# A change to a kernel

A Trainium2 kernel in raw Bass. Each change is traced through the code before it is run; then its result is given, and at the end why.

## The inputs

From the reference program:

~~~python
D_MODEL = 1024
BATCH = 1
SEQ = 256
DEPTH = 2
CHUNK = 64
D_A = D_MODEL // 2
S5_H = 16
S5_G = D_A // S5_H
S5_P = 64
DT_MIN = 1e-3
DT_MAX = 1e-1
D_B = D_MODEL - D_A
POOL_WINDOWS = (2, 4, 8, 16)
POOL_GROUPS = len(POOL_WINDOWS)
POOL_C = D_B // POOL_GROUPS
SB_HEADS = 16
SB_HEAD_DIM = D_MODEL // SB_HEADS
SB_BLOCK = 128
N_EXPERTS = 16
N_EXPERT_GROUPS = 4
EXPERTS_PER_GROUP = N_EXPERTS // N_EXPERT_GROUPS
TOP_K = 2
D_EXPERT = 512
PLE_DIM = 256
DEEPNORM_ALPHA = (2 * DEPTH) ** 0.25
DEEPNORM_BETA = (8 * DEPTH) ** -0.25
LN_EPS = 1e-5
N_EVEN = (DEPTH + 1) // 2
N_ODD = DEPTH // 2
F32 = jnp.float32
DEPTH_2 = 4
N_MIXERS = 3
N_CONV_LAYERS = (DEPTH_2 + 2) // 3
N_LRU_LAYERS = (DEPTH_2 + 1) // 3
N_MLA_LAYERS = DEPTH_2 // 3
CONV_WIDTH = 3
LRU_WIDTH = 1280
LRU_BLOCKS = 10
LRU_BLOCK_W = LRU_WIDTH // LRU_BLOCKS
LRU_CONV_WIDTH = 4
LRU_C = 8.0
MLA_HEADS = 8
Q_LORA_RANK = 384
KV_LORA_RANK = 256
QK_NOPE_DIM = 128
QK_ROPE_DIM = 64
V_HEAD_DIM = 128
Q_BLOCK = 128
def setup_inputs(seed=0):
    out = dict(first_inputs(seed))
    for name, value in second_inputs(seed + 1).items():
        if name != "x":
            out[name + "_2"] = value
    return out
def setup_inputs(seed=0):
    import zlib
    import numpy as np
    out = dict(_drawn_inputs(seed))
    spreads = {}
    factors = {'s5_lambda_re': 8.0,
     's5_c_im': 2.755,
     'lru_conv_b_2': 8.0,
     'lru_gate_a_b_2': 8.0,
     'lru_gate_x_b_2': 8.0,
     'mla_q_norm_2': 8.0,
     'mla_kv_norm_2': 8.0,
     'mla_qn_norm_2': 8.0,
     'mla_qr_norm_2': 8.0,
     'mla_kn_norm_2': 8.0,
     'mla_kr_norm_2': 8.0}
    for name, (base, spread) in spreads.items():
        noise = np.random.default_rng([zlib.crc32(name.encode()), seed]).standard_normal(out[name].shape)
        drawn = base * np.exp(spread * noise) if base else spread * noise
        out[name] = jnp.asarray(drawn.astype(out[name].dtype))
    for name, factor in factors.items():
        out[name] = (out[name] * factor).astype(out[name].dtype)
    return out
~~~

## The kernel

This version passes the check below. Parts that the changes do not touch are left out, as marked.

~~~python
import math
import concourse.bass as bass
import numpy as np
from concourse import mybir
from contextlib import ExitStack
from itertools import groupby
F32 = mybir.dt.float32
F32R = mybir.dt.float32r
BF16 = mybir.dt.bfloat16
I32 = mybir.dt.int32
ACT = mybir.ActivationFunctionType
ALU = mybir.AluOpType
AX = mybir.AxisListType
D = 1024
T = 256
P = 128
KC = D // P
TT = T // P
# ... lines 19 to 63 left out
    starts, at = [], 0
# ... lines 65 to 70 left out
SIGNALS = {
# ... lines 72 to 77 left out
    "act": ["step", "start hi", "x_hi", "x squared", "rms seed", "seed", "c_hi",
# ... lines 79 to 83 left out
    "dve": ["step", "start lo", "x", "x_lo", "rms variance", "rstd", "rstd copy", "z", "mean", "scaled", "c_lo",
# ... lines 85 to 96 left out
        self.new, self.count, self.last = {}, {}, None
    def __getitem__(self, name):
        return self.semaphores[name]
    def next(self, name, *index, tile=None):
        self.last = name
        self.count[name] = self.count.get(name, 0) + 1
        self.new[(name,) + index] = self.count[name]
        if tile is not None:
            self.new["tile", tile] = (name, self.count[name])
        return 1
    def at(self, name, *index):
        return self.known[(name,) + index] if self.known else 1
# ... lines 109 to 113 left out
def build(nc, dram, columns, stages, known):
    starts, n_tiles = stream_plan(stages)
    ctx = ExitStack()
    with ctx:
        def sb(name, shape, dtype=F32):
            return ctx.enter_context(nc.sbuf_tensor(name, shape, dtype))
        def sem(name):
            return ctx.enter_context(nc.semaphore(name))
# ... lines 122 to 127 left out
        x_hi = sb("x_hi", [P, KC, T], F32R)
        x_lo = sb("x_lo", [P, KC, T], F32R)
# ... lines 130 to 157 left out
        psum = [ctx.enter_context(nc.psum_tensor(f"bank{i}", [P, 2 * T], F32)) for i in range(8)]
        Q, Y = psum[:4], psum[4:]
# ... lines 160 to 173 left out
        pe_did, act_did, dve_did, pool_did = did["pe"], did["act"], did["dve"], did["pool"]
# ... lines 175 to 184 left out
        def column(name, i=0, n=1):
            at = columns[name] + i
            return par[:, at:at + n]
        def pair(ap, i):
            return ap[:, 2 * i:2 * i + 2, :]
        def bank(b):
            return b[:, :].rearrange("p (a t) -> p a t", t=T)
# ... lines 192 to 195 left out
        def tokens(tt):
            return slice(tt * P, (tt + 1) * P)
# ... lines 198 to 211 left out
        def split_hi(act, tiles=2):
            for n in range(act_at.tile, min(act_at.tile + tiles, n_tiles)):
# ... lines 214 to 217 left out
                nc.scalar.activation(w_hi[:, n % RING, :], raw[:, n % RING, :], ACT.Copy).then_inc(hi_done, 1)
                act_at.tile = n + 1
        def split_lo(dve, tiles=2):
            for n in range(dve_at.tile, min(dve_at.tile + tiles, n_tiles)):
                dve.wait_ge(hi_done, n + 1)
                nc.vector.tensor_tensor(w_lo[:, n % RING, :], raw[:, n % RING, :],
                                        w_hi[:, n % RING, :].bitcast(F32), ALU.subtract).then_inc(lo_done, 1)
# ... lines 225 to 248 left out
        def signal_product(last, result, t, b):
# ... lines 250 to 252 left out
            elif tile is not None:
                last.then_inc(pe_did["tile"], pe_did.next("tile", tile=tile))
        def product(pe, n_out, ks, xh, xl, out, fill, ready=None):
            for n in range(n_out):
                for k in range(ks):
# ... lines 258 to 261 left out
                    if k == 0 and n % 2 == 0:
                        before(pe, out(n)[0])
# ... lines 264 to 269 left out
        def number(b):
            return next(i for i, other in enumerate(psum) if other is b)
        def before(pe, b):
            for who, label in drained.pop(number(b), []):
                pe.wait_ge(did[who][label[0]], did[who].at(*label))
        def after(b, *users):
            drained[number(b)] = list(users)
        def kind(st):
            return "raw" if st < len(stages) and stages[st][0] in LN_STAGES else ("rms" if st < len(stages) else "end")
        def gain(st):
            s = stages[st]
            name = "ffn_norm" if s[0] == "ffn" else "mix_norm"
            i = s[1] if s[0] == "ffn" else {"conv0": 0, "lru": 1, "mla": 2, "conv1": 3}[s[0] + "".join(map(str, s[1:]))]
            return name, 8 * i
# ... lines 284 to 289 left out
        def rsqrt_act(act, v, r, label):
            link(act, "act", nc.scalar.activation(r, v, ACT.Ln))
            nc.scalar.activation(r, r, ACT.Exp, scale=-0.5).then_inc(act_did[label[0]], act_did.next(*label))
# ... lines 293 to 305 left out
        def close_pe(pe, st):
            if kind(st + 1) == "end":
                return
            if kind(st + 1) == "raw":
                for tt in range(TT):
                    if stages[st + 1][0] == "moe":
                        ple_pe(pe, st + 1, tt)
                    for q in range(2):
                        b = Q[2 * tt + q]
                        before(pe, b)
                        pe.wait_ge(dve_did["x"], dve_did.at("x", st, tt, q))
                        for c in range(4):
                            last = nc.tensor.transpose(b[:, c * P:(c + 1) * P], x[:, tt, (4 * q + c) * P:(4 * q + c + 1) * P], column("ident", 0, P))
                        last.then_inc(pe_did["x turned"], pe_did.next("x turned", st, tt, q))
                        after(b, ("dve", ("x_lo", st, tt, q)))
# ... lines 321 to 336 stand in the diff
                nc.scalar.preload_act_table_set("natural_log_exp_and_others")
                for tt in range(TT):
                    if tt == 0:
                        split_hi(act, late[0])
                    act.wait_ge(dve_did["mean"], dve_did.at("mean", st, tt))
                    link(act, "act", nc.scalar.activation(hidden_buf[:, 4 * tt:4 * tt + 4, :].rearrange("p a t -> p (a t)"), x[:, tt, :], ACT.Square,
                                                          bias=minus_mean[:, tt:tt + 1], accum_out=row_square[:, tt:tt + 1]))
                    link(act, "act", nc.scalar.activation(ln_rstd[:, tt:tt + 1], row_square[:, tt:tt + 1], ACT.Ln,
                                                          bias=column("ln_eps"), scale=1.0 / D))
                    nc.scalar.activation(ln_rstd[:, tt:tt + 1], ln_rstd[:, tt:tt + 1], ACT.Exp, scale=-0.5).then_inc(
                        act_did["seed"], act_did.next("seed", st, tt))
                    if tt == 0:
# ... lines 349 to 356 stand in the diff
                        act.wait_ge(pe_did["x turned"], pe_did.at("x turned", st, tt, q))
                        nc.scalar.activation(chunks_of(x_hi, tt, q), four(Q[2 * tt + q]), ACT.Copy).then_inc(
                            act_did["x_hi"], act_did.next("x_hi", st, tt, q))
            if nxt == "rms":
                for i in range(4):
# ... lines 362 to 370 stand in the diff
                act.wait_ge(dve_did["x"], dve_did.at("x", st, tt, half))
            nc.scalar.activation(hidden_buf[:, 4 * tt:4 * tt + 4, :].rearrange("p a t -> p (a t)"), x[:, tt, :], ACT.Square,
                                 accum_out=square_sum[:, tt:tt + 1]).then_inc(
                act_did["x squared"], act_did.next("x squared", st, tt))
        def close_dve(dve, st):
            late = LATE_TILES.get(stages[st][0], (0, 0))
            assert dve_at.tile + sum(late) == min(lead_of(st + 1), n_tiles), (st, dve_at.tile)
            if stages[st][0] in LN_STAGES:
                spare = Q if kind(st + 1) == "raw" else Y
                def add_z(tt, half):
                    dve.wait_ge(pe_did["y"], pe_did.at("y", st, tt, half))
                    part = x[:, tt, half_of(half)]
# ... lines 383 to 434 left out
                        dve.wait_ge(pe_did["y"], pe_did.at("y", st, tt, half))
                        part = x[:, tt, half_of(half)]
                        nc.vector.tensor_tensor(part, part, Y[2 * tt + half][:, :], ALU.add).then_inc(
                            dve_did["x"], dve_did.next("x", st, tt, half))
            nxt = kind(st + 1)
            if nxt == "end":
                return
            if nxt == "raw":
                for tt in range(TT):
                    for q in range(2):
                        dve.wait_ge(act_did["x_hi"], act_did.at("x_hi", st, tt, q))
                        nc.vector.tensor_tensor(chunks_of(x_lo, tt, q), four(Q[2 * tt + q]), chunks_of(x_hi, tt, q).bitcast(F32), ALU.subtract).then_inc(
# ... lines 447 to 459 stand in the diff
                    act_did["x_hi"], act_did.next("x_hi", -1, i))
        def first_x_dve(dve):
            for i in range(4):
                dve.wait_ge(act_did["x_hi"], act_did.at("x_hi", -1, i))
                nc.vector.tensor_tensor(pair(x_lo, i), pair(x_first, i), pair(x_hi, i).bitcast(F32), ALU.subtract).then_inc(
                    dve_did["x_lo"], dve_did.next("x_lo", -1, i))
        def four(b):
            return b[:, :].rearrange("p (c t) -> p c t", t=P)
        def chunks_of(ap, tt, q):
            return ap[:, 4 * q:4 * q + 4, tokens(tt)]
        def input_ready(pe, st, tiles=range(TT)):
            def ready(k):
                if st and kind(st) == "raw":
# ... lines 473 to 478 stand in the diff
        def rms_act(act, st):
            nc.scalar.preload_act_table_set("natural_log_exp_and_others")
            act.wait_ge(dve_did["rms variance"], dve_did.at("rms variance", st))
            rsqrt_act(act, mean_square, rstd_tok, ("rms seed", st))
        def rms_dve(dve, st):
            dve.wait_ge(act_did["x squared"], act_did.at("x squared", st - 1, TT - 1))
            nc.vector.tensor_scalar(mean_square, square_sum, 1.0 / D, NORM_EPS, ALU.mult, ALU.add).then_inc(
                dve_did["rms variance"], dve_did.next("rms variance", st))
            dve.wait_ge(act_did["rms seed"], act_did.at("rms seed", st))
            newton_dve(dve, mean_square, rstd_tok, newton_tok, ("rstd", st))
        def spread_pe(pe, st, b):
            before(pe, b)
            pe.wait_ge(dve_did["rstd"], dve_did.at("rstd", st))
            for tt in range(TT):
                last = nc.tensor.matmul(b[:, tokens(tt)], rstd_tok[:, tt:tt + 1].to_broadcast([P, P]), column("ident", 0, P),
# ... lines 494 to 501 left out
        def ffn_pe(pe, st):
# ... lines 503 to 510 left out
            def up(u, part, banks, label):
                for first in (4 * part, 4 * part + 2):
                    n = take_tile()
                    for tt in range(TT):
                        if first == 0:
                            before(pe, banks[tt])
                        for j in range(SLABS_PER_TILE):
# ... lines 518 to 520 left out
                            mm = three_by_token(banks[tt][:, :], x_hi[:, k, tokens(tt)], x_lo[:, k, tokens(tt)],
# ... lines 522 to 525 left out
                        elif tile is not None:
                            mm.then_inc(pe_did["tile"], pe_did.next("tile", tile=tile))
            def turn_h(u):
                for b in H3:
                    before(pe, b)
                pairs = widths[u] // (2 * P)
                for tt in range(TT):
                    pe.wait_ge(dve_did["h"], dve_did.at("h", st, u, tt))
                    for j in range(pairs):
                        for c in (2 * j, 2 * j + 1):
                            mm = nc.tensor.transpose(bank(H3[j])[:, c % 2, tokens(tt)], hidden[:, tt, c * P:(c + 1) * P], column("ident", 0, P))
# ... lines 537 to 540 left out
            def down(u, part):
                chunks_ = widths[u] // P
                for c in (2 * part, 2 * part + 1):
                    n = take_tile()
                    pe.wait_ge(dve_did["h_lo"], dve_did.at("h_lo", st, u, part))
                    for tt in range(TT):
                        for half in range(2):
                            b = Y[2 * tt + half]
                            if u == 0:
                                before(pe, b)
                            final = u == last_unit and c == chunks_ - 1
                            mm = three_by_token(b[:, :], h_hi[:, c, tokens(tt)], h_lo[:, c, tokens(tt)],
# ... lines 553 to 556 left out
                            elif end:
# ... lines 558 to 584 left out
        def ffn_act(act, st):
            widths = unit_widths()
            def silu(u, tt):
# ... lines 588 to 593 left out
                nc.scalar.activation(gate_act[:, tt, 0:n], H1[tt][:, 0:n], ACT.Silu, scale=rstd_tok[:, tt:tt + 1]).then_inc(
                    act_did["silu"], act_did.next("silu", st, u, tt))
            def round_h(u):
                for j in range(widths[u] // (2 * P)):
# ... lines 598 to 601 left out
                    nc.scalar.activation(pair(h_hi, j), bank(H3[j]), ACT.Copy).then_inc(
# ... lines 603 to 608 left out
            for u, width in enumerate(widths):
# ... lines 610 to 621 left out
                elif u:
# ... lines 623 to 630 left out
        def ffn_dve(dve, st):
# ... lines 632 to 644 left out
            def rest_of_h(u):
                for j in range(widths[u] // (2 * P)):
                    dve.wait_ge(act_did["h_hi"], act_did.at("h_hi", st, u, j))
                    nc.vector.tensor_tensor(pair(h_lo, j), bank(H3[j]), pair(h_hi, j).bitcast(F32), ALU.subtract).then_inc(
# ... lines 649 to 678 left out
        def ple_pe(pe, st, half):
            li = stages[st][1]
            assert pe_at.block == (starts[st] + half) * BLOCKS_PER_TILE
            for n in (starts[st] + half,):
# ... lines 683 to 685 left out
                for tt in range(TT):
                    b = Y[2 * tt + half]
                    before(pe, b)
                    for k in range(2):
                        c = 2 * li + k
                        mm = three_by_token(b[:, :], p_hi[:, c, tokens(tt)], p_lo[:, c, tokens(tt)], slab_of(n, SLAB * k), k == 0, k == 1)
                    mm.then_inc(pe_did["ple"], pe_did.next("ple", st, tt, half, tile=n if tt == TT - 1 else None))
                    after(b, ("dve", ("ple part", st, tt, half)))
        def moe_pe(pe, st):
            logits = Q[0][:, 0:2 * TT * N_EXPERTS].rearrange("p (t j e) -> p t j e", t=TT, j=2)
            before(pe, Q[0])
            pe.wait_ge(dve_did["start lo"], dve_did.at("start lo", "router"))
            for tt in range(TT):
                for k in range(KC):
                    input_ready(pe, st, [tt])(k)
                    nc.tensor.matmul(logits[:, tt, :, :], x_hi[:, k, tokens(tt)], rw[:, k, :, :], start=k == 0, stop=False, skip_group_check=True)
                    last = nc.tensor.matmul(logits[:, tt, 0, :], x_lo[:, k, tokens(tt)], rw[:, k, 0, :], start=False, stop=k == KC - 1,
# ... lines 703 to 705 left out
            for half in range(2):
                for part in range(4):
# ... lines 708 to 710 left out
                    for tt in range(TT):
                        b = Q[2 * (1 - half) + tt]
                        before(pe, b)
                        for j in range(SLABS_PER_TILE):
                            k = SLABS_PER_TILE * part + j
                            mm = three_by_token(b[:, :], x_hi[:, k, tokens(tt)], x_lo[:, k, tokens(tt)], slab_of(n, SLAB * j), k == 0, k == KC - 1)
# ... lines 717 to 720 left out
                        elif tile is not None:
# ... lines 722 to 725 left out
        def moe_act(act, st):
            def tanh_of_gate(half):
                for tt in range(TT):
                    act.wait_ge(pe_did["ple gate"], pe_did.at("ple gate", st, half, tt))
                    nc.scalar.activation(ple_tanh[:, tt, half_of(half)], Q[2 * (1 - half) + tt][:, :], ACT.Tanh, scale=0.5).then_inc(
# ... lines 731 to 733 left out
            nc.scalar.activation(routing[:, 0:32], routing[:, 480:512], ACT.Tanh, scale=0.5).then_inc(
                act_did["router tanh"], act_did.next("router tanh", st))
            split_hi(act)
            for tt in range(TT):
                nc.scalar.activation(x_rows_hi[:, tt, :], x[:, tt, :], ACT.Copy).then_inc(act_did["x_hi"], act_did.next("x_hi", st, "rows", tt))
# ... lines 739 to 742 left out
            for i in range(3):
                act.wait_ge(pe_did["gathered"], pe_did.at("gathered", st, "turned", i))
                n = min(2, SLOT_TILES - 2 * i)
                nc.scalar.activation(slots_turned[:, 2 * i:2 * i + n, :], bank(Q[(2, 3, 1)[i]])[:, 0:n, :], ACT.Copy).then_inc(
                    act_did["xg_hi"], act_did.next("xg_hi", st, "turned", i))
            split_hi(act)
            for i in range(4):
                act.wait_ge(pe_did["gathered"], pe_did.at("gathered", st, i))
                nc.scalar.activation(pair(x_hi, i), bank(Q[i]), ACT.Copy).then_inc(act_did["xg_hi"], act_did.next("xg_hi", st, i))
            for k in range(KC):
                act.wait_ge(pe_did["gathered"], pe_did.at("gathered", st, 4 + k))
                nc.scalar.activation(xg_hi[:, k, :], Q[k % 4][:, 0:REST], ACT.Copy).then_inc(act_did["xg_hi"], act_did.next("xg_hi", st, 4 + k))
        def ranks_pe(pe, st):
            hot = routing[:, 384:392].rearrange("p (t g) -> p t g", t=TT)
            out = Q[0][:, 0:3 * GROUPS].rearrange("p (r g) -> p r g", r=3)
            before(pe, Q[0])
# ... lines 759 to 767 left out
        def gather_pe(pe, st):
            before(pe, Q[0])
# ... lines 770 to 778 left out
            for i in range(3):
                before(pe, Q[(2, 3, 1)[i]])
                for j in range(2 * i, min(2 * i + 2, SLOT_TILES)):
                    for tt in range(TT):
                        last = nc.tensor.transpose(bank(Q[(2, 3, 1)[i]])[:, j % 2, tokens(tt)], slots[:, tt, j * P:(j + 1) * P], column("ident", 0, P))
                last.then_inc(pe_did["gathered"], pe_did.next("gathered", st, "turned", i))
                after(Q[(2, 3, 1)[i]], ("act", ("xg_hi", st, "turned", i)))
            for i in range(4):
                before(pe, Q[i])
                for c in (2 * i, 2 * i + 1):
                    for tt in range(TT):
                        if i == 0:
                            pe.wait_ge(dve_did["x_lo"], dve_did.at("x_lo", st, "rows", tt))
# ... lines 792 to 797 left out
            for k in range(KC):
                b = Q[k % 4]
                before(pe, b)
# ... lines 801 to 806 left out
        def router_act(act):
            nc.scalar.activation(rw[:, :, 0, :], column("router_w", 0, KC * N_EXPERTS).rearrange("p (k e) -> p k e", e=N_EXPERTS), ACT.Copy).then_inc(
                act_did["start hi"], act_did.next("start hi", "router"))
        def router_dve(dve):
            dve.wait_ge(act_did["start hi"], act_did.at("start hi", "router"))
            nc.vector.tensor_tensor(rw[:, :, 1, :], column("router_w", 0, KC * N_EXPERTS).rearrange("p (k e) -> p k e", e=N_EXPERTS),
                                    rw[:, :, 0, :].bitcast(F32), ALU.subtract).then_inc(dve_did["start lo"], dve_did.next("start lo", "router"))
# ... lines 814 to 826 left out
        def moe_dve(dve, st):
# ... lines 828 to 836 left out
            for tt in range(TT):
                dve.wait_ge(act_did["x_hi"], act_did.at("x_hi", st, "rows", tt))
                nc.vector.tensor_tensor(x_rows_lo[:, tt, :], x[:, tt, :], x_rows_hi[:, tt, :].bitcast(F32), ALU.subtract).then_inc(
                    dve_did["x_lo"], dve_did.next("x_lo", st, "rows", tt))
# ... lines 841 to 844 left out
            for i in range(4):
                dve.wait_ge(act_did["xg_hi"], act_did.at("xg_hi", st, i))
                nc.vector.tensor_tensor(pair(x_lo, i), bank(Q[i]), pair(x_hi, i).bitcast(F32), ALU.subtract).then_inc(
                    dve_did["xg_lo"], dve_did.next("xg_lo", st, i))
            for k in range(KC):
                dve.wait_ge(act_did["xg_hi"], act_did.at("xg_hi", st, 4 + k))
                nc.vector.tensor_tensor(xg_lo[:, k, :], Q[k % 4][:, 0:REST], xg_hi[:, k, :].bitcast(F32), ALU.subtract).then_inc(
                    dve_did["xg_lo"], dve_did.next("xg_lo", st, 4 + k))
        slot_gate = norm[:, 42:42 + 4 * SLOT_TILES]
        def slots_dve(dve, st):
# ... lines 855 to 879 left out
            v(nc.vector.tensor_tensor(offset, slot.unsqueeze(2).to_broadcast([P, TT, SLOT_TILES]),
                                      column("tile_base", 0, SLOT_TILES).unsqueeze(1).to_broadcast([P, TT, SLOT_TILES]), ALU.subtract))
# ... lines 882 to 887 left out
        def input_of(pos, tt, k):
            if pos == 0:
                return x_hi[:, k, tokens(tt)], x_lo[:, k, tokens(tt)]
            return xg_hi[:, k, tokens(pos - 1)], xg_lo[:, k, tokens(pos - 1)]
# ... lines 892 to 899 left out
        def h_part(ap, u, j):
            return pair(ap, j) if UNITS[u][2] == TT else ap[:, 0:4, tokens(u % 2)]
        def experts_pe(pe, st):
# ... lines 903 to 908 left out
            def up(u, part, banks, label):
                pos, e, visits = UNITS[u]
                for first in (4 * part, 4 * part + 2):
                    n = take_tile()
                    for tt in range(visits):
                        if first == 0:
                            before(pe, banks[tt])
# ... lines 916 to 926 left out
                        elif tile is not None:
                            mm.then_inc(pe_did["tile"], pe_did.next("tile", tile=tile))
            def turn_h(u):
                visits = UNITS[u][2]
                for j in range(visits):
                    before(pe, H3[j])
                for tt in range(visits):
                    pe.wait_ge(dve_did["h"], dve_did.at("h", st, u, tt))
                    for c in range(4):
                        j, at = (c // 2, bank(H3[c // 2])[:, c % 2, tokens(tt)]) if visits == TT else (0, H3[0][:, c * P:(c + 1) * P])
                        mm = nc.tensor.transpose(at, hidden[:, tt, c * P:(c + 1) * P], column("ident", 0, P))
# ... lines 938 to 941 left out
            def down(u, half):
                pos, e, visits = UNITS[u]
                for first in (0, 2):
# ... lines 945 to 947 left out
                    for tt in range(visits):
                        b = y_bank(pos, tt, half)
                        if e == 0 and first == 0:
                            before(pe, b)
                        for c in (first, first + 1):
                            side = tokens(tt if visits == TT else u % 2)
# ... lines 954 to 959 left out
                        elif tile is not None:
                            mm.then_inc(pe_did["tile"], pe_did.next("tile", tile=tile))
            def scatter(pos, half):
# ... lines 963 to 967 left out
                for t in range(TT):
                    b = Y[2 * t + half]
                    if pos == 0:
                        before(pe, b)
                    for tt in parts:
                        at = slots_turned[:, slot_tile(pos, tt), tokens(t)]
# ... lines 974 to 1009 left out
        def experts_act(act, st):
# ... lines 1011 to 1018 left out
            def round_h(u):
                visits = UNITS[u][2]
                for j in range(visits):
# ... lines 1022 to 1025 left out
                    nc.scalar.activation(h_part(h_hi, u, j), turned(H3[j], visits), ACT.Copy).then_inc(
                        act_did["h_hi"], act_did.next("h_hi", st, u, j))
            def round_y(pos, half):
                for tt in range(TT if pos == 0 else 1):
# ... lines 1030 to 1032 left out
                    nc.scalar.activation(y_hi[:, y_slot(pos, tt, half), :], y_bank(pos, tt, half)[:, :], ACT.Copy).then_inc(
# ... lines 1034 to 1056 left out
        def experts_dve(dve, st):
# ... lines 1058 to 1067 left out
            def rest_of_h(u):
                visits = UNITS[u][2]
                for j in range(visits):
                    dve.wait_ge(act_did["h_hi"], act_did.at("h_hi", st, u, j))
                    nc.vector.tensor_tensor(h_part(h_lo, u, j), turned(H3[j], visits), h_part(h_hi, u, j).bitcast(F32), ALU.subtract).then_inc(
                        dve_did["h_lo"], dve_did.next("h_lo", st, u, j))
            def rest_of_y(pos, half):
                for tt in range(TT if pos == 0 else 1):
                    dve.wait_ge(act_did["y_hi"], act_did.at("y_hi", st, pos, tt, half))
                    at = y_slot(pos, tt, half)
                    nc.vector.tensor_tensor(y_lo[:, at, :], y_bank(pos, tt, half)[:, :], y_hi[:, at, :].bitcast(F32), ALU.subtract).then_inc(
# ... lines 1079 to 1105 left out
        def outer_pe(pe, st, ks, k_first, k_last, held=0, behind_first=None):
# ... lines 1107 to 1114 left out
            def slab(tt, n, b, k, half, last):
                if k == k_first:
                    before(pe, Y[2 * tt + half])
                mm = three_by_token(Y[2 * tt + half][:, :], c_hi[:, k, tokens(tt)], c_lo[:, k, tokens(tt)], slab_of(n, b),
# ... lines 1119 to 1122 left out
                elif end:
                    mm.then_inc(pe_did["tile"], pe_did.next("tile", tile=n))
            def ready(k, half):
                if k % 2 == 0 and half == 0:
                    pe.wait_ge(dve_did["c_lo"], dve_did.at("c_lo", st, k // 2))
                elif k == 1 and half == 0 and stages[st][0] == "s5":
# ... lines 1129 to 1206 left out
        def round_c(act, st, i, src, who, label):
            act.wait_ge(did[who][label[0]], did[who].at(*label))
            nc.scalar.activation(pair(c_hi, i), src, ACT.Copy).then_inc(act_did["c_hi"], act_did.next("c_hi", st, i))
        def rest_of_c(dve, st, i, src):
            dve.wait_ge(act_did["c_hi"], act_did.at("c_hi", st, i))
            nc.vector.tensor_tensor(pair(c_lo, i), src, pair(c_hi, i).bitcast(F32), ALU.subtract).then_inc(
                dve_did["c_lo"], dve_did.next("c_lo", st, i))
        conv_u = region(0, KC, T + 2)
        conv_c = region(2100, 2, T)
        conv_y = region(2700, 2, T)
        conv_b = region(3300, 2, T)
        conv_out = region(4096, KC, T)
        def conv_bank(f):
            return psum[f % 8]
        def conv_pe(pe, st):
            for i in range(4):
                for j, name in enumerate(("conv c", "conv h", "conv b")):
                    f = 3 * i + j
                    b = conv_bank(f)
# ... lines 1226 to 1232 stand in the diff
            split_hi(act)
            rms_act(act, st)
            for i in range(4):
                for _ in range(3):
                    split_hi(act)
                round_c(act, st, i, pair(conv_out, i), "dve", ("conv out", st, i))
            for _ in range(3):
                split_hi(act)
        def conv_dve(dve, st):
            split_lo(dve)
            link(dve, "dve", nc.vector.memset(conv_u[:, :, 0:2], 0.0))
# ... lines 1244 to 1287 left out
        def token_product(pe, st, half, ks, xh, xl, name):
            for tt in range(2):
                before(pe, psum[2 * half + tt])
            for k in range(ks):
# ... lines 1292 to 1294 left out
                for tt in range(2):
                    out = psum[2 * half + tt][:, :]
# ... lines 1297 to 1301 left out
            for tt in range(2):
                after(psum[2 * half + tt], ("dve", (name + " copy", st, 2 * half + tt)))
        def sb_rows(h_):
            return slice(SB_DIM * (h_ % 2), SB_DIM * (h_ % 2) + SB_DIM)
        def sb_bank(h_):
            return psum[2 + 2 * ((h_ // 2 + 1) % 3) + h_ % 2]
        def sb_pe(pe, st):
            product(pe, 2 * KC, KC, x_hi, x_lo, lambda n: (psum[n // 2], bank(psum[n // 2])[:, n % 2, :]),
                    lambda n: ("qk", st, n // 2) if n % 2 else None, input_ready(pe, st))
            for f in range(8):
                after(psum[f], ("act", ("q", st, f)) if f < 4 else ("dve", ("k", st, f)))
            def scores(c):
                heads = (2 * c, 2 * c + 1)
                for h_ in heads:
                    before(pe, sb_bank(h_))
# ... lines 1317 to 1334 left out
            def values(c):
                b = psum[c // 2 % 2]
                if c % 2 == 0:
                    before(pe, b)
# ... lines 1339 to 1348 left out
            token_product(pe, st, 0, KC, x_hi, x_lo, "v")
            scores(0)
            scores(1)
            token_product(pe, st, 1, KC, x_hi, x_lo, "v")
# ... lines 1353 to 1360 left out
        def sb_act(act, st):
            def logs(c):
# ... lines 1363 to 1369 left out
                link(act, "act", nc.scalar.activation(both, both, ACT.Exp, scale=-1.0))
                nc.scalar.activation(both, both, ACT.Ln, bias=1.0).then_inc(act_did["log"], act_did.next("log", st, c))
            for f in range(4):
                split_hi(act)
                act.wait_ge(pe_did["qk"], pe_did.at("qk", st, f))
                nc.scalar.activation(pair(sb_q, f), bank(psum[f]), ACT.Copy, scale=SB_DIM ** -0.5).then_inc(
# ... lines 1376 to 1382 left out
            for c in range(2, SB_PAIRS + 2):
                if c in (5, 7, 9):
                    i = (c - 5) // 2
                    round_c(act, st, i, bank(psum[i % 2]), "pe", ("values", st, 2 * i + 1))
# ... lines 1387 to 1395 left out
            round_c(act, st, 3, bank(psum[1]), "pe", ("values", st, 7))
            split_hi(act)
        def sb_dve(dve, st):
# ... lines 1399 to 1415 left out
            for f in range(4, 8):
                split_lo(dve)
                dve.wait_ge(pe_did["qk"], pe_did.at("qk", st, f))
                nc.vector.tensor_copy(pair(sb_k, f - 4), bank(psum[f])).then_inc(dve_did["k"], dve_did.next("k", st, f))
            def copy_v(half):
                for tt in range(2):
                    dve.wait_ge(pe_did["v"], pe_did.at("v", st, 2 * half + tt))
                    nc.vector.tensor_copy(sb_v[:, tt, half * 512:(half + 1) * 512], psum[2 * half + tt][:, :]).then_inc(
# ... lines 1424 to 1434 left out
            for c in range(2, SB_PAIRS + 2):
# ... lines 1436 to 1443 left out
                if c in (5, 7, 9):
                    i = (c - 5) // 2
                    rest_of_c(dve, st, i, bank(psum[i % 2]))
            split_lo(dve)
            rest_of_c(dve, st, 3, bank(psum[1]))
# ... lines 1449 to 1459 left out
        def lru_gate_bank(g):
            return psum[5 + g if g < 3 else g - 1]
        def lru_inner_bank(g, j):
            return psum[(2 * g + j) % 8]
        def lru_pe(pe, st):
            def fill(name, g, b, first=False):
                product(pe, 2, KC, x_hi, x_lo, lambda n: (b, bank(b)[:, n, :]), lambda n: (name, st, g) if n else None,
                        input_ready(pe, st) if first else None)
                after(b, ("dve", (name, st, g)))
            for g in range(LG):
                fill("rec", g, psum[g], g == 0)
                if g == 0:
                    spread_pe(pe, st, psum[7])
            for g in range(3):
                fill("gate", g, lru_gate_bank(g))
            for g in range(LG):
                pe.wait_ge(dve_did["inner lo"], dve_did.at("inner lo", st, g))
                for j, name in enumerate(("r", "i")):
                    b = lru_inner_bank(g, j)
                    before(pe, b)
# ... lines 1480 to 1488 left out
        def lru_setup_act(act, st):
            link(act, "act", nc.scalar.activation(small[:, 32:32 + LC], column("lru_lam", 0, LC), ACT.Abs))
            nc.scalar.activation(small[:, 32:32 + LC], small[:, 32:32 + LC], ACT.Exp, scale=-1.0).then_inc(
                act_did["lam"], act_did.next("lam", st))
        def lru_act(act, st):
            split_hi(act)
            rms_act(act, st)
            for g in range(LG):
                act.wait_ge(dve_did["rec"], dve_did.at("rec", st, g))
                for c in (2 * g, 2 * g + 1):
                    last = nc.scalar.activation(lru_x[:, c, :], lru_in[:, c, 0:T], ACT.Identity,
                                                bias=column("lru_conv_b", c), scale=column("lru_conv_w", c))
# ... lines 1501 to 1503 left out
                nc.scalar.activation(pair(c_hi, g), pair(lru_x, g), ACT.Copy).then_inc(
# ... lines 1505 to 1513 left out
            for g in range(LG):
                for j, (name, dst) in enumerate((("r", lru_r), ("i", lru_i))):
                    act.wait_ge(pe_did[name], pe_did.at(name, st, g))
                    for n in range(2):
                        c = 2 * g + n
                        last = nc.scalar.activation(dst[:, c, :], bank(lru_inner_bank(g, j))[:, n, :], ACT.Tanh,
                                                    bias=half_bias[:, j * LC + c:j * LC + c + 1], scale=0.5)
# ... lines 1521 to 1523 left out
            for g in range(LG):
                act.wait_ge(dve_did["log a"], dve_did.at("log a", st, g))
                nc.scalar.activation(pair(lru_a, g), pair(lru_r, g), ACT.Exp)
                link(act, "act", nc.scalar.activation(pair(lru_x, g), pair(lru_r, g), ACT.Exp, scale=2.0))
# ... lines 1528 to 1530 left out
            for g in range(LG):
                act.wait_ge(dve_did["minus b2"], dve_did.at("minus b2", st, g))
                nc.scalar.activation(pair(lru_x, g), pair(lru_x, g), ACT.Sqrt, scale=-1.0).then_inc(
# ... lines 1534 to 1560 left out
        def lru_dve(dve, st):
# ... lines 1562 to 1566 left out
            spread_dve(dve, st, psum[7])
            def inner_lo(g):
                dve.wait_ge(act_did["inner hi"], act_did.at("inner hi", st, g))
                nc.vector.tensor_tensor(pair(c_lo, g), pair(lru_x, g), pair(c_hi, g).bitcast(F32), ALU.subtract).then_inc(
                    dve_did["inner lo"], dve_did.next("inner lo", st, g))
            for g in range(LG):
                dve.wait_ge(pe_did["rec"], pe_did.at("rec", st, g))
                nc.vector.tensor_tensor(lru_in[:, 2 * g:2 * g + 2, 3:], bank(psum[g]), over_pair(rstd[:, :]), ALU.mult).then_inc(
# ... lines 1575 to 1633 left out
        def reduce_angle(dve, angle, turns, label):
            link(dve, "dve", nc.vector.tensor_scalar(turns, angle, 1.0 / TWO_PI, ROUND, ALU.mult, ALU.add))
            link(dve, "dve", nc.vector.tensor_scalar(turns, turns, ROUND, None, ALU.subtract))
# ... lines 1637 to 1640 left out
        def sine_act(act, angle, size, sine, cosine, label):
            link(act, "act", nc.scalar.activation(size, angle, ACT.Abs))
            nc.scalar.activation(sine, angle, ACT.Sin)
            nc.scalar.activation(cosine, size, ACT.Sin, bias=column("half_pi"), scale=-1.0).then_inc(
# ... lines 1645 to 1649 left out
        QK_SCALE = 1.0 / math.sqrt(192.0)
# ... lines 1651 to 1672 left out
        def head_bank(g, tt):
            return psum[HEAD_BANKS[g][tt]]
# ... lines 1675 to 1681 left out
        def mla_pe(pe, st):
            assert pe_at.block == starts[st] * BLOCKS_PER_TILE
            for b in Q:
                before(pe, b)
            ready = input_ready(pe, st)
            for part, first, count in (("a", 0, 2), ("a", 2, 2), ("b", 0, 4), ("a", 4, 2), ("a", 6, 2), ("b", 4, 4)):
# ... lines 1688 to 1691 left out
                for tt in range(TT):
                    out = (Q[tt] if part == "a" else Q[2 + tt])[:, 0:width]
                    for j in range(count):
# ... lines 1695 to 1697 left out
                        mm = three_by_token(out, x_hi[:, k, tokens(tt)], x_lo[:, k, tokens(tt)], (w_hi[:, n % RING, cols], w_lo[:, n % RING, cols]),
# ... lines 1699 to 1702 left out
                    elif tile is not None:
# ... lines 1704 to 1713 left out
                    last = nc.tensor.transpose(bank(Y[c // 2])[:, c % 2, tokens(tt)], latent[:, tt, c * P:(c + 1) * P], column("ident", 0, P))
# ... lines 1715 to 1748 left out
                            last = nc.tensor.transpose(bank(psum[b])[:, c % 2, tokens(tt)], rows[:, tt, c * P:(c + 1) * P], column("ident", 0, P))
# ... lines 1750 to 1761 left out
                last = nc.tensor.transpose(psum[2][:, tokens(tt)], kr_turned[:, tt, :], column("ident", 0, P))
# ... lines 1763 to 1785 left out
                    last = nc.tensor.transpose(b[:, s_], m_p[:, n % 3, s_], column("ident", 0, P))
# ... lines 1787 to 1807 left out
        def mla_act(act, st):
# ... lines 1809 to 1824 left out
            for tt in range(TT):
                nc.scalar.activation(latent[:, tt, 0:384], Q[tt][:, 0:384], ACT.Copy, scale=latent_f[:, tt, 0:1]).then_inc(
# ... lines 1827 to 1848 left out
            for g in ("v0", "v1"):
                for tt in range(TT):
                    act.wait_ge(pe_did["heads"], pe_did.at("heads", st, g, tt))
                    half = int(g[1])
                    nc.scalar.activation(m_v[:, tt, half_of(half)], head_bank(g, tt)[:, :], ACT.Copy).then_inc(
                        act_did["turned copy"], act_did.next("turned copy", st, g, tt))
            def copy_q(i):
                act.wait_ge(pe_did["turned"], pe_did.at("turned", st, "q", i))
                nc.scalar.activation(pair(m_q, i), bank(psum[Q_TURNED[i]]), ACT.Copy, scale=column("qn")).then_inc(
# ... lines 1858 to 1860 left out
            for i in range(2):
                act.wait_ge(pe_did["turned"], pe_did.at("turned", st, "r", i))
                nc.scalar.activation(pair(m_qr, i), bank(psum[R_TURNED[i]]), ACT.Copy).then_inc(
                    act_did["turned copy"], act_did.next("turned copy", st, "r", i))
            act.wait_ge(pe_did["turned"], pe_did.at("turned", st, "kr"))
            nc.scalar.activation(m_kr, psum[2][:, 0:T], ACT.Copy).then_inc(act_did["turned copy"], act_did.next("turned copy", st, "kr"))
            copy_q(2)
            copy_q(3)
            for n in range(HEADS + 4):
                if n < HEADS:
                    s8 = 8 * (n % 3)
                    act.wait_ge(dve_did["minus max"], dve_did.at("minus max", st, n))
                    for j, s_ in enumerate((slice(0, P), slice(P, WIDE))):
                        last = nc.scalar.activation(m_p[:, n % 3, s_], m_p[:, n % 3, s_], ACT.Exp, bias=small[:, s8 + j:s8 + j + 1],
                                                    scale=QK_SCALE, accum_out=small[:, s8 + 2 + j:s8 + 3 + j])
# ... lines 1876 to 1878 left out
                if 1 < n < HEADS + 2:
# ... lines 1880 to 1882 left out
                    nc.scalar.activation(m_pt[:, n % 2, :], Q[2 + n % 2][:, 0:WIDE], ACT.Copy).then_inc(
# ... lines 1884 to 1889 left out
        def mla_dve(dve, st):
# ... lines 1891 to 1971 left out
            for i in range(4):
                dve.wait_ge(pe_did["turned"], pe_did.at("turned", st, "k", i))
                nc.vector.tensor_scalar(pair(m_k, i), bank(psum[K_TURNED[i]]), column("kn"), None, ALU.mult).then_inc(
# ... lines 1975 to 2130 left out
        def s5_act(act, st):
            for f in S5_FILLS:
                split_hi(act, 1)
                act.wait_ge(pe_did["uv"], pe_did.at("uv", st, f))
                nc.scalar.activation(pair((s5_u, s5_v)[f // 2], f % 2), bank(Y[f]), ACT.Copy).then_inc(
# ... lines 2136 to 2151 left out
            nc.scalar.activation(p_hi[:, :, :], ple_raw, ACT.Copy, scale=0.5).then_inc(act_did["start hi"], act_did.next("start hi", "p"))
# ... lines 2153 to 2162 left out
            def gelu(c, n):
                act.wait_ge(dve_did["s5 y"], dve_did.at("s5 y", st, c))
                link(act, "act", nc.scalar.activation(s5_u[:, c:c + n, :], s5_u[:, c:c + n, :], ACT.Gelu_apprx_tanh))
                nc.scalar.activation(c_hi[:, c:c + n, :], s5_u[:, c:c + n, :], ACT.Copy).then_inc(
# ... lines 2167 to 2172 left out
            def tanh(c, n):
                act.wait_ge(pe_did["glu"], pe_did.at("glu", st, c // 2))
                nc.scalar.activation(s5_tanh[:, c:c + n, :], bank(Q[1 + c // 2])[:, c % 2:c % 2 + n, :], ACT.Tanh, scale=0.5).then_inc(
                    act_did["glu"], act_did.next("glu", st, c))
            def gated_hi(c, n):
                act.wait_ge(dve_did["gated y"], dve_did.at("gated y", st, c))
                nc.scalar.activation(c_hi[:, c:c + n, :], s5_out[:, c:c + n, :], ACT.Copy, scale=0.5).then_inc(
# ... lines 2180 to 2196 left out
        tt, stt, ts = nc.vector.tensor_tensor, nc.vector.scalar_tensor_tensor, nc.vector.tensor_scalar
# ... lines 2198 to 2236 left out
        def s5_dve(dve, st):
# ... lines 2238 to 2297 left out
            def yg_lo(c, n):
                dve.wait_ge(act_did["yg hi"], act_did.at("yg hi", st, c))
                tt(c_lo[:, c:c + n, :], s5_u[:, c:c + n, :], c_hi[:, c:c + n, :].bitcast(F32), ALU.subtract).then_inc(
# ... lines 2301 to 2313 left out
            for g in range(4):
                w = 2 ** (g + 1)
                stt(sums[g % 2][:, g, :], sums[g % 2][:, g, :], 1.0 / w, s5_v[:, g, :], ALU.mult, ALU.subtract).then_inc(
# ... lines 2317 to 2348 left out
            nc.vector.scalar_tensor_tensor(p_lo[:, :, :], ple_raw, 0.5, p_hi[:, :, :].bitcast(F32), ALU.mult, ALU.subtract).then_inc(
# ... lines 2350 to 2354 left out
            def gated_lo(c, n):
                dve.wait_ge(act_did["c_hi"], act_did.at("c_hi", st, S5_C_PARTS[c]))
                stt(c_lo[:, c:c + n, :], s5_out[:, c:c + n, :], 0.5, c_hi[:, c:c + n, :].bitcast(F32), ALU.mult, ALU.subtract).then_inc(
# ... lines 2358 to 2533 left out
    out, at = [], 0
# ... lines 2535 to 2552 left out
    columns, at = {}, 0
# ... lines 2554 to 2684 left out
~~~

## The check

Each version is built for the chip and then run in the instruction-level simulator with its race detector on. The run must end, and the outputs must be finite and agree with the reference within bounds. A version can fail by a data race, a semaphore race, a deadlock, NaN or inf, wrong values, a read of memory that it has not written, or a refusal by the build. The simulator fills memory that was never written with NaN and refuses most reads of bytes that still belong to an earlier tile.

## Change 1, to the kernel above

~~~diff
--- before.py
+++ after.py
@@ -321,16 +321,14 @@
                 return
             for b in Q:
                 before(pe, b)
-            for tt in range(TT):
-                for i in range(4):
+            for i in range(4):
+                for tt in range(TT):
                     if i % 2 == 0:
                         pe.wait_ge(dve_did["x"], dve_did.at("x", st, tt, i // 2))
                     for c in (2 * i, 2 * i + 1):
                         last = nc.tensor.transpose(bank(Q[i])[:, c % 2, tokens(tt)], x[:, tt, c * P:(c + 1) * P], column("ident", 0, P))
-                    if tt == TT - 1:
-                        last.then_inc(pe_did["x turned"], pe_did.next("x turned", st, i))
-            for i in range(4):
-                after(Q[i], ("dve", ("x_lo", st, i)))
+                last.then_inc(pe_did["x turned"], pe_did.next("x turned", st, i))
+                after(Q[i], ("dve", ("x_lo", st, 2 * i + 1)))
         def close_act(act, st):
             if stages[st][0] in LN_STAGES:
                 late = LATE_TILES[stages[st][0]]
@@ -349,8 +347,6 @@
                         split_hi(act, late[1])
             assert act_at.tile == min(lead_of(st + 1), n_tiles), (st, act_at.tile)
             nxt = kind(st + 1)
-            if nxt == "rms":
-                square_x(act, st, 0)
             if nxt == "raw":
                 for tt in range(TT):
                     for q in range(2):
@@ -362,9 +358,9 @@
                     act.wait_ge(pe_did["x turned"], pe_did.at("x turned", st, i))
                     name, at = gain(st + 1)
                     for c in (2 * i, 2 * i + 1):
-                        last = nc.scalar.activation(x_hi[:, c, :], bank(Q[i])[:, c % 2, :], ACT.Copy, scale=column(name, at + c))
-                    last.then_inc(act_did["x_hi"], act_did.next("x_hi", st, i))
-            if nxt == "rms":
+                        nc.scalar.activation(x_hi[:, c, :], bank(Q[i])[:, c % 2, :], ACT.Copy, scale=column(name, at + c)).then_inc(
+                            act_did["x_hi"], act_did.next("x_hi", st, c))
+                square_x(act, st, 0)
                 square_x(act, st, 1)
         def square_x(act, st, tt):
             for half in range(2):
@@ -447,13 +443,12 @@
                             dve_did["x_lo"], dve_did.next("x_lo", st, tt, q))
                 split_lo(dve, late[1])
                 return
-            for i in range(4):
-                dve.wait_ge(act_did["x_hi"], act_did.at("x_hi", st, i))
+            for c in range(KC):
+                dve.wait_ge(act_did["x_hi"], act_did.at("x_hi", st, c))
                 name, at = gain(st + 1)
-                for c in (2 * i, 2 * i + 1):
-                    last = nc.vector.scalar_tensor_tensor(x_lo[:, c, :], bank(Q[i])[:, c % 2, :], column(name, at + c),
-                                                          x_hi[:, c, :].bitcast(F32), ALU.mult, ALU.subtract)
-                last.then_inc(dve_did["x_lo"], dve_did.next("x_lo", st, i))
+                nc.vector.scalar_tensor_tensor(x_lo[:, c, :], bank(Q[c // 2])[:, c % 2, :], column(name, at + c),
+                                               x_hi[:, c, :].bitcast(F32), ALU.mult, ALU.subtract).then_inc(
+                    dve_did["x_lo"], dve_did.next("x_lo", st, c))
         def first_x_act(act):
             for i in range(4):
                 nc.scalar.activation(pair(x_hi, i), pair(x_first, i), ACT.Copy).then_inc(
@@ -473,6 +468,8 @@
                     if k % 4 == 0:
                         for tt in tiles:
                             pe.wait_ge(dve_did["x_lo"], dve_did.at("x_lo", st - 1, tt, k // 4))
+                elif st:
+                    pe.wait_ge(dve_did["x_lo"], dve_did.at("x_lo", st - 1, k))
                 elif k % 2 == 0:
                     pe.wait_ge(dve_did["x_lo"], dve_did.at("x_lo", st - 1, k // 2))
             return ready
@@ -1226,7 +1223,7 @@
                     product(pe, 2, KC, x_hi, x_lo, lambda n: (b, bank(b)[:, n, :]),
                             lambda n: (name, st, i) if n else None, input_ready(pe, st) if f == 0 else None)
                     after(b, ("dve", (name, st, i)))
-                    if f == 0:
+                    if f == 1:
                         spread_pe(pe, st, Y[3])
             outer_pe(pe, st, range(KC), 0, KC - 1)
         def conv_act(act, st):
~~~

### Trace

**Step 1. The hunks in order.**
- H1, `close_pe`, rms path: the loops become `i` outer, `tt` inner. `"x turned"` (st, i) is signalled after both `tt` of bank `Q[i]`. `after(Q[i], ...)` now names `("x_lo", st, 2*i+1)`.
- H2, `close_act`: `square_x(act, st, 0)` is removed from before the copies.
- H3, `close_act`: each copy of chunk `c` out of `bank(Q[i])[:, c % 2, :]` increments `"x_hi"` (st, c), 8 signals instead of 4. Both `square_x` calls follow the copies.
- H4, `close_dve`: a loop over `c` in 0..7 waits on `"x_hi"` (st, c), reads `bank(Q[c // 2])[:, c % 2, :]` and `x_hi[:, c, :]`, writes `x_lo[:, c, :]`, and signals `"x_lo"` (st, c).
- H5, `input_ready`: for `st` nonzero and not raw, PE waits on `"x_lo"` (st-1, k) for every k.
- H6, `conv_pe`: `spread_pe(pe, st, Y[3])` moves from `f == 0` to `f == 1`.

**Step 2. H1, the waits of the transposes.** The wait is `if i % 2 == 0: pe.wait_ge(dve_did["x"], at("x", st, tt, i // 2))`.
- i=0 waits on (0,0) and (1,0), and reads columns 0..255 of `x[:, tt]`.
- i=1 has no wait and reads columns 256..511. These lie in half 0, covered by the waits of i=0 earlier on the PE queue.
- i=2 waits on (0,1) and (1,1), columns 512..767.
- i=3 reads 768..1023, also half 1.

Is the increment on the right instruction? `last` is the transpose at tt=1, c=2i+1, the fourth into `Q[i]`. The Trainium skill, "TensorE: Matmul & The Clock Gate", states that matmuls start and finish in program order and that a transpose is a matmul. The signal therefore covers all four writes to the bank. `for b in Q: before(pe, b)` still stands ahead of the loop. PE's side is sound.

**Step 3. Do the labels and the build still agree?**
- ACT produces `("x_hi", st, c)` for c=0..7, and DVE consumes the same eight.
- DVE produces `("x_lo", st, c)` for c=0..7. `after` uses 1, 3, 5 and 7, and `ready` uses (st-1, 0..7), so all of them exist.
- For st=0, `elif st:` is false and `k // 2` gives (-1, 0..3), which `first_x_dve` produces.
- Other users of these labels may sit in the left-out lines, and they are not judged here.
- The operands are unchanged: one PSUM tensor input, one SBUF input and a pointer scalar.
- Each added `then_inc` sits on an instruction that carried none, or replaces the one it carried.

Nothing printed gives the build a reason to refuse.

**Step 4. H3 with H4, the two readers of bank `Q[i]`.** `psum` tensors are `[P, 2 * T]` fp32, which is 512 × 4 = 2048 bytes per partition, one whole bank. `bank(b)[:, 0, :]` is bytes 0..1023 and `bank(b)[:, 1, :]` is bytes 1024..2047 of that bank, on all 128 partitions.

Before the change, the signal for bank i hung on the second copy, `last.then_inc(... ("x_hi", st, i))`. DVE entered `Q[i]` only after ACT's pair of reads, and ACT had moved on to `Q[i+1]`.

After the change, let n be the `"x_hi"` count before the close. ACT runs:
- `wait "x turned" (st,0)`
- copy c=0, reads `Q[0]` bytes 0..1023, count n+1
- copy c=1, reads `Q[0]` bytes 1024..2047, count n+2
- `wait "x turned" (st,1)`
- copy c=2, reads `Q[1]` bytes 0..1023, count n+3

DVE runs:
- c=0: waits for n+1, reads `Q[0]` bytes 0..1023
- c=1: waits for n+2, reads `Q[0]` bytes 1024..2047
- c=2: waits for n+3, reads `Q[1]` bytes 0..1023

Is DVE's read at c=0 ordered against ACT's read at c=1? DVE's wait is met when copy c=0 completes. Copy c=1 is next on ACT's queue. The printed loop body has no wait between the two copies and no wait on `"x_lo"`. DVE c=0 does not wait for n+2, so no semaphore path joins the two instructions in either direction.

The Trainium skill, "PSUM — Partial Sum Buffer", states that two different engines on one bank and quadrant at once collide. This includes a ScalarE read with a VectorE read, and disjoint columns of the bank. Both instructions span all four quadrants, so the exemption for different quadrants does not apply.

The middle trip repeats it: DVE c=4 (n+5) against ACT c=5 on `Q[2]`. So does the last: DVE c=6 (n+7) against ACT c=7 on `Q[3]`. The odd trips wait for the bank's last ACT read and are ordered. The finding is four unordered ACT/DVE pairs on one PSUM bank at every close whose next stage has kind `"rms"`. Such closes exist, since `gain` lists conv0, lru, mla, conv1 and ffn stages.

**Step 5. H4, the data dependencies and the release of the banks.** DVE c reads `x_hi[:, c, :]` after the signal on the copy that wrote it. PE's writes reach DVE through ACT's wait on `"x turned"`. The next PE write to `Q[i]` waits for `"x_lo"` (st, 2i+1), which follows `"x_hi"` (st, 2i+1) and DVE's earlier read at 2i. In SBUF the chunks are handed over properly, and the only conflict is in the bank.

**Step 6. H2, the moved `square_x`.** The call carried `act.wait_ge(dve_did["x"], at("x", st, tt, half))` for tt=0. The copies never read `x`, so they lose nothing they need, and the waits travel with the call. Now two Square activations stand next to each other. They write `hidden_buf[:, 0:4]` and `hidden_buf[:, 4:8]`, and `square_sum[:, 0]` and `square_sum[:, 1]`, which are disjoint. `rms_dve` waits on `("x squared", st - 1, TT - 1)`, still the later of the two. Can the later squares deadlock? They wait only on `"x"`, which DVE signals before its `"x_hi"` waits, so no cycle forms.

**Step 7. H5.** `ready(k)` for k=0, 3 and 7 waits on `"x_lo"` chunks 0, 3 and 7. Each implies the `x_hi` chunk of the same number through DVE's wait. The waits are finer than before and each matches the chunk read.

**Step 8. H6.** `conv_bank(f)` is `psum[f % 8]` and `Y[3]` is `psum[7]`, first filled by a product at f=7. The spread at f=1 still precedes that fill. `spread_pe` calls `before(pe, b)` and waits on `"rstd"`. That signal depends on `"x squared"` and `"rms seed"`, and `rms_act` comes after one `split_hi(act)`. PE now runs the product of f=1 before the spread, and its weight tiles need `split_hi` and `split_lo`. Whether those tiles are split ahead of `rms_act` and of DVE's spread wait depends on the lead counts and on the body of `conv_dve`. Both are left out, so a hang here can be neither shown nor excluded.

**Step 9. Forecast.** The unordered pair in step 4 follows from printed lines alone and holds on every schedule. It appears at the first rms close, before the following `conv_pe` reaches its moved spread. A hang from H6 is only possible and would come later. The version is expected to fail with a PSUM bank conflict on `Q[0]`, between DVE's `scalar_tensor_tensor` at c=0 and ACT's copy at c=1.

Verdict before the run: it fails with a data race (chance of passing: 10 in 100).

### Result

The version failed with a data race.

~~~text
PsumBankConflict: PSUM bank conflict (core 0): DVE READ(bank0) and the earlier Activation READ(bank0) both use PSUM bank 0, partitions 0-31, and nothing orders them: the earlier instruction is Activation instruction #732 and engine DVE is only synchronized with Activation instructions through #731.
Prior Instruction I-6163 : ACT Activation out=[dt.float32r@x_hi_set+256:[[2048, 128], [1, 256]]] in=[dt.float32@bank0_set+256:[[512, 128], [1, 256]], 0, dt.float32@par_set+50:[[1709, 128], [1, 1]], 0] func=ActivationFunctionType.Copy  update:S[act_x_hi]++1
Current Instruction I-10265 : DVE TensorScalarPtr wait:S[act_x_hi]>=21 out=[dt.float32r@x_lo_set:[[2048, 128], [1, 256]]] in=[dt.float32@bank0_set:[[512, 128], [1, 256]], dt.float32@par_set+49:[[1709, 128], [1, 1]], dt.float32@x_hi_set:[[2048, 128], [1, 256]]] op0=AluOpType.mult reverse0=False op1=AluOpType.subtract reverse1=False apply_transpose=False is_tensor_scalar_addr=False is_scalar_tensor_tensor=True is_tensor_tensor_scan=False negate_second_output=False  update:S[dve_x_lo]++1
~~~

## Trying a fix

Step 4 found this fault. DVE's `scalar_tensor_tensor` at c=0 waits for `act_x_hi` 21 and so covers Activation #731, while #732, the copy of c=1 at `bank0` offset 256, is unordered. A repair must make each DVE read wait for its bank's second copy.

~~~diff
--- before.py
+++ after.py
@@ -445,5 +445,5 @@
                 return
             for c in range(KC):
-                dve.wait_ge(act_did["x_hi"], act_did.at("x_hi", st, c))
+                dve.wait_ge(act_did["x_hi"], act_did.at("x_hi", st, 2 * (c // 2) + 1))
                 name, at = gain(st + 1)
                 nc.vector.scalar_tensor_tensor(x_lo[:, c, :], bank(Q[c // 2])[:, c % 2, :], column(name, at + c),
~~~

Both DVE reads of `Q[c // 2]` now follow ACT's second copy from that bank, on all four banks, and the later PE write still waits for `("x_lo", st, 2 * i + 1)`. ACT never waits for `"x_lo"` in the copy loop, so no cycle arises, and no count changes. The remaining risk is the spread at f=1, whose weight tiles are likely split in time, though left-out lead counts decide that. Chance of passing: 83 in 100.

The patched version passed the check.

The patch cures the fault: with the bank conflict gone, the check passes. The patched version was not run on a chip. "A repair must make each DVE read wait for its bank's second copy" is too strict, since ACT's second copy from a bank could wait for DVE's first read of that bank instead. The patch gives up DVE's even-chunk start before ACT's odd-chunk copy; `"x_lo"` stays per chunk. The forecast's "likely split in time" guessed at left-out lines, and no run tested `if f == 1:` alone.

## Why change 1 failed

The deciding rule comes from the Trainium skill, "PSUM — Partial Sum Buffer": two engines on one bank and quadrant must be ordered, even two readers on disjoint columns. In the passing kernel `last.then_inc(act_did["x_hi"], act_did.next("x_hi", st, i))` sat on the second copy, so DVE entered a bank after both ACT reads.

A chip is at risk too wherever the two reads meet in time (not run): the skill states that overlapping ScalarE and VectorE reads of one bank and quadrant raise `PSUM_COLLISION`, status 1004, and mostly return wrong data.

The trace in hindsight. Step 4 decided it, naming the very pair in the message. Step 8 left a hang from `if f == 1:` open because the lead counts and the body of `conv_dve` are left out. The patched version keeps that line, the moved `square_x` calls and `elif st:`, so in the simulator none of them fails there. Step 3 set aside other users of the labels; the patched version keeps the per-chunk `"x_hi"` and `"x_lo"` labels and passes. Step 9's placing of this close ahead of a `conv_pe` spread rested on the stage order, which is left out.

To carry over. When a signal between two engines that read PSUM is split from one per bank into one per chunk, check whether the first reader still has a read left in the same bank and quadrant after each signal, with nothing that orders it against the second reader's. Disjoint columns of one bank do not separate ScalarE from VectorE; different quadrants, different banks or a wait in either direction do.
